# A change to a kernel

A Trainium2 kernel in raw Bass. Each change is traced through the code before it is run; then its result is given, and at the end why.

## The inputs

From the reference program:

~~~python
D_MODEL = 1024
BATCH = 1
SEQ = 512
DEPTH = 2
MEM_LEN = 256
GRID_W = 64
CHUNK = 128
Q_BLOCK = 128
EPS = 1e-6
GM_GROUPS = 4
GM_GROUP_DIM = 128
GM_WIDTH = GM_GROUPS * GM_GROUP_DIM
HEAD_DIM = 64
N_Q_HEADS = 8
N_KV_HEADS = 2
Q_PER_KV = N_Q_HEADS // N_KV_HEADS
ATT_WIDTH = N_Q_HEADS * HEAD_DIM
KV_WIDTH = N_KV_HEADS * HEAD_DIM
ROPE_THETA = 10000.0
MIX_WIDTH = GM_WIDTH + ATT_WIDTH
IN_WIDTH = 2 * GM_WIDTH + ATT_WIDTH + 2 * KV_WIDTH
SPLITS = (GM_WIDTH, 2 * GM_WIDTH, 2 * GM_WIDTH + ATT_WIDTH, 2 * GM_WIDTH + ATT_WIDTH + KV_WIDTH)
X_HEADS = 4
X_HEAD_DIM = D_MODEL // X_HEADS
N_EXPERTS = 16
EC_FACTOR = 2
EXPERT_FF = 1024
PLE_DIM = 256
N_EVEN = (DEPTH + 1) // 2
N_ODD = DEPTH // 2
RWKV_HEADS = 8
RWKV_HEAD_DIM = 64
RWKV_WIDTH = RWKV_HEADS * RWKV_HEAD_DIM
DECAY_RANK = 64
ICLR_RANK = 64
GATE_RANK = 128
RWKV_SHIFT_COLS = 3 * RWKV_WIDTH + DECAY_RANK + ICLR_RANK
RWKV_COLS = RWKV_SHIFT_COLS + GATE_RANK
RWKV_GN_EPS = 64e-5
HYENA_COLS = 3 * HYENA_WIDTH
def setup_inputs(seed=0):
    out = dict(first_inputs(seed))
    for name, value in second_inputs(seed + 1).items():
        if name != "x":
            out[name + "_2"] = value
    return out
def setup_inputs(seed=0):
    import zlib
    import numpy as np
    out = dict(_drawn_inputs(seed))
    spreads = {}
    factors = {'xattn_norm_g': 4.101,
     'mem_norm_g': 3.825,
     'rwkv_w_up_2': 2.758,
     'rwkv_a0_2': 6.008,
     'rwkv_ln_w_2': 8.0,
     'rwkv_ln_b_2': 8.0,
     'hy_f_freq_2': 2.73,
     'na_norm_2': 8.0,
     'na_q_g_2': 8.0,
     'na_k_g_2': 8.0,
     'na_rpb_2': 8.0,
     'ffn_norm_2': 4.071,
     'ffn_conv_b_2': 4.104,
     'ple_norm_2': 150.154}
    for name, (base, spread) in spreads.items():
        noise = np.random.default_rng([zlib.crc32(name.encode()), seed]).standard_normal(out[name].shape)
        drawn = base * np.exp(spread * noise) if base else spread * noise
        out[name] = jnp.asarray(drawn.astype(out[name].dtype))
    for name, factor in factors.items():
        out[name] = (out[name] * factor).astype(out[name].dtype)
    return out
~~~

## The kernel

This version passes the check below. Parts that the changes do not touch are left out, as marked.

~~~python
import math
from contextlib import ExitStack, contextmanager
import numpy as np
import concourse.bass as bass
from concourse import mybir
F32 = mybir.dt.float32
F32R = mybir.dt.float32r
U32 = mybir.dt.uint32
ALU = mybir.AluOpType
ACT = mybir.ActivationFunctionType
AX_X = mybir.AxisListType.X
P = 128
T = 512
D = 1024
KT = D // P
TT = T // P
BANK = 512
EPS = 1e-6
GRID_W = 64
MEM = 256
HEAD = 64
# ... lines 22 to 36 left out
        self.landed = [ctx.enter_context(nc.semaphore(f"weights_landed{i}")) for i in range(slots + lent)]
# ... lines 38 to 40 left out
        self.tiles = [tile[:, i, :] for i in range(slots)] + [None] * lent
# ... lines 42 to 48 left out
    def lend(self, tiles, until, at=0):
# ... lines 50 to 52 left out
        src, n = self.pieces[0]
        to, src = (a.rearrange("p (k n) -> p k n", n=n)[:, :, cols] for a in (self.tiles[0][:, 0:src.shape[1]], src))
# ... lines 55 to 83 left out
        src, cols = self.pieces[i]
# ... lines 85 to 88 left out
    made = 0
    def sbuf(self, ctx, name, shape, dtype=F32):
        self.made += 1
        return ctx.enter_context(self.nc.sbuf_tensor(f"{name}_{self.made}", shape, dtype))
# ... lines 93 to 102 left out
    def link(ins):
        count[0] += 1
        ins.then_inc(sem, 1)
        eng.wait_ge(sem, count[0])
        return ins
# ... lines 108 to 112 left out
    for _, h, _, n in piece_shapes(rows, cols, tall, wide):
# ... lines 114 to 123 left out
    def __init__(self, src, rows, outs_of, evac, engine, n_tok=T, gain=None, norm=None, made_by=None, wait_made=None,
                 lag=0, after=None, tall=KT, made_at=None, view=None):
        self.view = view or ((lambda a: a), (lambda a: a))
        self.staggered = False
        self.src, self.rows, self.outs_of, self.evac, self.engine = src, rows, outs_of, evac, engine
        self.n_tok, self.gain, self.norm, self.made_by, self.wait_made = n_tok, gain, norm, made_by, wait_made
        self.lag, self.after, self.tall, self.made_at = lag, after or {}, tall, made_at
        self.outs = [o for outs in outs_of for o in outs]
        self.bank, self.ordinal, self.whole, self.unit = ({} for _ in range(4))
class Norm:
    def __init__(self, src, tiles, inv_n, n_tok=T, by_token=False, gain=None, square_at=0, spread_at=0, root_at=None,
                 made_by=None, wait_made=None, keep=None, weight=None, eps=0):
        self.keep, self.weight, self.eps = keep, weight, eps
        self.src, self.tiles, self.inv_n, self.n_tok, self.by_token = src, list(tiles), inv_n, n_tok, by_token
# ... lines 138 to 151 left out
    def __init__(self, K, ctx, jobs, norms, sems, slots=9, banks=8):
        self.K, self.ring, self.jobs, self.norms, self.slots, self.banks = K, K.ring, jobs, norms, slots, banks
# ... lines 154 to 162 left out
        if any(n.keep is None for n in norms):
# ... lines 164 to 169 left out
        self.units, self.tiles, piece = [], [], self.ring.fed
# ... lines 171 to 198 left out
        block, holder = 0, [-1] * self.BLOCKS
        made = bank = lo = 0
# ... lines 201 to 235 left out
        self.squares = []
# ... lines 237 to 337 left out
        link = linker(act, self.alink)
# ... lines 339 to 382 left out
        link = linker(dve, self.dlink)
# ... lines 384 to 431 left out
        link = linker(pool, self.plink)
# ... lines 433 to 517 left out
        block, sems = ctx.enter_context(stage(nc, *Chain.SEMS, *names))
# ... lines 519 to 521 left out
        def _(sp):
            if first is not None:
                first(sp)
            K.ring.feed(sp, C.n_pieces)
            if then is not None:
                then(sp)
        @block.tensor
        def _(pe):
            C.tensor(pe)
        @block.scalar
        def _(act):
            C.scalar(act)
        @block.vector
        def _(dve):
            C.vector(dve)
        @block.gpsimd
        def _(pool):
            C.gpsimd(pool)
def spread_heads(pe, K, to, scale):
    for t in range(TT):
        for h in range(2):
            ins = pe.matmul(to[HALF * h:HALF * h + HALF, t * P:(t + 1) * P], scale[:, t, h:h + 1].to_broadcast([P, HALF]),
                            K.ident, start=True, stop=True)
    return ins
def sum_heads(pe, K, to, src):
    for t in range(TT):
        ins = pe.matmul(to[:, 2 * t:2 * t + 2], src[:, t * P:(t + 1) * P], K.ones_head[:, 0:P:HALF], start=True, stop=True)
    return ins
def head_norms(K, parts, fold=False, load=None):
# ... lines 551 to 553 left out
    QUAD, LANES = 4, 32
    quads = n // QUAD
    with ExitStack() as ctx:
# ... lines 557 to 559 left out
        block, (squared, summed, rooted, turned, inverse, spread, scaled) = ctx.enter_context(stage(
            nc, "squared", "squares_summed", "roots_ready", "roots_turned", "inverse_roots_ready", "roots_spread", "scaled"))
        SUMS, TURN, SPREAD = 0, 2, 4
        @block.sync
        def _(sp):
            if load is not None:
                load(sp)
            K.ring.feed(sp, 0)
# ... lines 568 to 629 left out
def attention(K, heads, n_keys, q_of, k_of, v_of, out_of, scale, window=False):
# ... lines 631 to 635 left out
    with ExitStack() as ctx:
# ... lines 637 to 639 left out
        st = K.sbuf(ctx, "softmax_stats", [P, 3, 4])
# ... lines 641 to 707 left out
        def _(dve):
            link = linker(dve, dlink)
            def row_max(i):
# ... lines 711 to 735 left out
        def _(act):
            def copy(i):
                act.wait_ge(turned, i + 1)
                h, qt = divmod(i, TT)
                if h >= 2 and qt == 0:
                    act.wait_ge(out_ready, n_d * (h - 1))
                act.copy(probT[:, h % 2, :, qt * P:(qt + 1) * P], ps_t(i).rearrange("p (s q) -> p s q", q=P))\
                    .then_inc(turned_kept, 1)
# ... lines 744 to 773 left out
def residual(K):
    return dict(evac=lambda i, dve, ps, link, r: dve.tensor_tensor(K.x[:, i, :], ps, K.x[:, i, :], ALU.add),
# ... lines 776 to 782 stand in the diff
    rows = lambda a: slice(HALF * a, HALF * a + HALF)
    beside = {0: ("rotate", 1), 2: ("gate", 0), 3: ("rotate", 2), 4: ("gate", 1), 5: ("gate", 2), 7: ("rotate", 3),
              8: ("gate", 3)}
    nth = {j: m for m, j in enumerate(sorted(beside))}
# ... lines 787 to 793 stand in the diff
        roots = K.sbuf(ctx, "head_roots", [P, 5, TT, 2])
        sq = K.sbuf(ctx, "gate_squares", [P, T])
        mix = K.sbuf(ctx, "mixed", [P, T])
# ... lines 797 to 816 stand in the diff
            K.ring.feed(sp, 0)
        @block.scalar
        def _(act):
            link = linker(act, alink)
            def gain(m):
                act.wait_ge(squared, m + 1)
                i = order[m]
                act.activation(qk[:, i, :], qk[:, i, :], ACT.Copy, scale=k_gain if i == KEY else q_gain).then_inc(scaled, 1)
            def exponential(j):
# ... lines 826 to 829 left out
                for a in range(2):
                    act.activation(prob[:, b, a, :], K.psum[:, 2 * (j % 2) + a, :], ACT.Exp, bias=st[:, b, 2 + a:3 + a],
                                   scale=q_root[:, 0, j // TT, j % TT, a:a + 1],
                                   accum_out=st[:, b, 4 + a:5 + a]).then_inc(exp_done, 1)
            def copy(j):
# ... lines 835 to 838 left out
                for a in range(2):
# ... lines 840 to 845 stand in the diff
                link(act.activation(sq[:, :], v[:, t, :], ACT.Square, accum_out=gs[:, 0, t:t + 1]))
# ... lines 847 to 855 stand in the diff
            for j in range(n):
                if j + 1 < n:
                    exponential(j + 1)
                copy(j)
        @block.tensor
        def _(pe):
            def sums(m):
                i = order[m]
                pe.wait_ge(squared, m + 1)
                sum_heads(pe, K, K.psum[:, SIDE, 2 * TT * i:2 * TT * (i + 1)], squares[:, i, :]).then_inc(summed, 1)
            def swap(i):
                pe.wait_ge(scaled, order.index(i) + 1)
                pe.matmul(K.psum[:, swap_bank(i), :], K.swap, qk[:, i, :], start=True, stop=True).then_inc(swapped, 1)
            def blend(g):
                if g == 0:
                    pe.wait_ge(gate_landed, 32)
                    pe.wait_ge(v_normed, TT)
                for t in range(TT):
                    ins = pe.matmul(K.psum[:, SIDE, t * P:(t + 1) * P], v[:, t, g * P:(g + 1) * P], ws[:, g, :],
                                    start=True, stop=True)
                ins.then_inc(mixed, 1)
# ... lines 877 to 894 left out
            def out(j):
# ... lines 896 to 900 left out
                if qt == 0 and p == 2:
                    pe.wait_ge(freed, 2 + len(beside))
# ... lines 903 to 910 left out
            ins.then_inc(values_turned, 1)
            sums(0)
            sums(1)
            swap(KEY)
            sums(2)
            swap(0)
# ... lines 917 to 936 stand in the diff
            link = linker(dve, dlink)
            for m, i in enumerate(order):
                dve.tensor_tensor(squares[:, i, :], qk[:, i, :], qk[:, i, :], ALU.mult).then_inc(squared, 1)
            def rotate(i, m):
                k = order.index(i)
                dve.wait_ge(scaled, k + 1)
                link(dve.tensor_tensor(part[:, 0, :], qk[:, i, :], tab[:, 0, :], ALU.mult))
                dve.wait_ge(swapped, k + 1)
                dve.tensor_tensor(part[:, 1, :], K.psum[:, swap_bank(i), :], tab[:, 1, :], ALU.mult).then_inc(freed, 1)
                dve.wait_ge(freed, m + 1)
# ... lines 947 to 951 left out
            def gate(g, m):
                dve.wait_ge(mixed, g + 1)
                dve.scalar_tensor_tensor(out=mix[:, :].rearrange("p (n i) -> p n i", n=TT),
                                         in0=K.psum[:, SIDE, :].rearrange("p (n i) -> p n i", n=TT),
                                         scalar=gate_gain[:, g:g + 1], in1=bs[:, g:g + 1, :].to_broadcast([P, TT, P]),
                                         op0=ALU.mult, op1=ALU.add).then_inc(freed, 1)
                dve.wait_ge(freed, m + 1)
                link(dve.tensor_tensor(u[:, g, :], u[:, g, :], mix[:, :], ALU.mult))
            def row_max(j):
                b = j % 3
                p, qt = divmod(j, TT)
                dve.wait_ge(scores, j + 1)
                link(dve.reduce_max(st[:, b, MAX], K.psum[:, 2 * (j % 2):2 * (j % 2) + 2, :], AX_X))
                dve.tensor_tensor(st[:, b, NMAX], st[:, b, MAX], q_root[:, 1, p, qt, :], ALU.mult).then_inc(nmax_ready, 1)
            def keep(p):
                dve.wait_ge(out_ready, p + 1)
                dve.tensor_copy(out_of(p), K.psum[:, OUT[p], :]).then_inc(out_kept, 1)
            dve.wait_ge(rope_landed, 16)
# ... lines 970 to 987 stand in the diff
                dve.wait_ge(exp_done, 2 * (j + 1))
                link(dve.reciprocal(st[:, b, INV], st[:, b, SUM]))
                for a in range(2):
                    dve.tensor_scalar(prob[:, b, a, :], prob[:, b, a, :], st[:, b, 6 + a:7 + a], None, ALU.mult)\
# ... lines 992 to 996 left out
                if j in beside:
                    what, i = beside[j]
                    (rotate if what == "rotate" else gate)(i, 2 + nth[j])
            keep(pairs - 1)
def first_half(K, l):
    nc = K.nc
    c = lambda name, n: K.cols(name, l, n)
    with ExitStack() as ctx:
        both = K.sbuf(ctx, "branches", [P, KT, T])
        u, att, o = both[:, 0:4, :], both[:, 4:8, :], both
        with ExitStack() as inner:
            qk = K.sbuf(inner, "qk", [P, 5, T])
            vv = K.sbuf(inner, "vv", [P, TT, P])
            q_root = K.sbuf(inner, "q_roots", [P, 2, 4, TT, 2])
# ... lines 1011 to 1016 stand in the diff
                    if i < 12:
# ... lines 1018 to 1023 left out
                def into(u_done):
# ... lines 1025 to 1028 left out
                    here = K.x_here if l == 0 else None
                    norm = Norm(stream(K), range(KT), 1.0 / D, by_token=True, spread_at=2, wait_made=here)
# ... lines 1031 to 1039 stand in the diff
            v = K.sbuf(inner, "v", [P, MEM // P, D])
            def keep_memory(i, eng, ps, link, r):
# ... lines 1042 to 1045 left out
            def around():
# ... lines 1047 to 1056 left out
                back = Job(lambda t: both[:, t, :], D, [columns_of(D)], tall=4, made_at=lambda t: 5 if t < 4 else 7,
# ... lines 1058 to 1065 left out
            attention(K, dict(n=4, k_pieces=2, d_pieces=2, d_width=P, out_base=lambda h_: 0), MEM,
# ... lines 1067 to 1069 left out
                      out_of=lambda h_, d: o[:, 2 * h_ + d, :], scale=(D // 4) ** -0.5)
        experts(K, l, o)
class Experts:
    GATE, UP, TURN, ROWS, MISC = 0, 1, 2, 3, 4
# ... lines 1074 to 1076 left out
        self.K, self.l, self.both, self.ring = K, l, both, K.ring
# ... lines 1078 to 1080 left out
        self.total = K.sbuf(ctx, "sum_of_squares", [P, T])
# ... lines 1082 to 1096 left out
    def project(self):
        K = self.K
# ... lines 1099 to 1127 left out
        def load(sp):
            sp.dma_start(self.router[:, :, :], K.dram["w_router"][self.l].rearrange("p (k e) -> p k e", e=N_EXPERTS))\
                .then_inc(self.landed, 16)
        chain(K, make, "tables_landed", "router_ready", "x_turned", "hi_kept", "lo_kept", first=load, slots=8, banks=5)
    def run(self):
        K, nc, ring = self.K, self.K.nc, self.K.ring
        NE, GROUP = N_EXPERTS, self.GROUP
        W = GROUP * CAP
        psum = K.psum
        with ExitStack() as ctx:
# ... lines 1138 to 1142 left out
            st = K.sbuf(ctx, "router_stats", [P, 6, TT])
# ... lines 1144 to 1171 left out
            def _(sp):
                sp.dma_start(places[:, :], K.dram["places"]).then_inc(landed, 16)
                ring.feed(sp, 6 * NE)
            @block.gpsimd
            def _(pool):
                pool.memset(ones_row[:, :], 1.0).then_inc(ones_made, 1)
                gain = K.cols("final_norm_g", 0, KT)
                pool.tensor_tensor(K.final_gain, gain, K.cols("mix_norm_2", 0, KT), ALU.mult).then_inc(columns_made, 1)
                pool.tensor_tensor(K.final_weight, gain, gain, ALU.mult).then_inc(columns_made, 1)
# ... lines 1181 to 1438 left out
        def _(sp):
            K.ring.feed(sp, 0)
            sp.wait_ge(K.rwkv_landed, 48)
        @block.gpsimd
        def _(pool):
            pool.memset(K.resets, 1.0).then_inc(made, 1)
            pool.wait_ge(made, 1)
            pool.memset(chunks(K.resets)[:, :, 0:1], 0.0).then_inc(made, 1)
            pool.wait_ge(made, 2)
# ... lines 1448 to 1461 left out
        def _(act):
            act.activation(sg[:, :], z[:, 13, :], ACT.Sigmoid).then_inc(alink, 1)
            for d in range(2):
                act.wait_ge(mixed, d + 1)
                act.activation(wa[0:HALF, d, :], wa[0:HALF, d, :], ACT.Tanh).then_inc(alink, 1)
# ... lines 1467 to 1469 left out
        self.K, self.hp, self.z, self.wa, self.lora, self.x, self.w, self.norms = K, hp, z, wa, lora, x, w, norms
# ... lines 1471 to 1473 left out
        self.bias = rest[:, 26 + hp:27 + hp]
        self.tiles = ((XM, 4 + hp), (XR, hp), (XV, 8 + hp))
# ... lines 1476 to 1478 left out
        self.scaled, self.mixed, self.proj, self.gates, self.csum = sems
    def part_2(self, sems):
        self.squared, self.keyed, self.factors, self.keys, self.made, self.ssum, self.rooted = sems
# ... lines 1482 to 1501 left out
        for a, (slot, bias) in enumerate(((XQ, "rwkv_w0_2"), (XA, "rwkv_a0_2"))):
# ... lines 1503 to 1506 left out
        back = (lambda a: a) if d == 0 else (lambda a: a[:, ::-1])
# ... lines 1508 to 1549 left out
        def _(sp):
            K.ring.feed(sp, 0)
        @block.tensor
        def _(pe):
            early.low_rank(pe, 0, 0)
            early.low_rank(pe, 1, 2)
            early.sums(pe, 4)
# ... lines 1557 to 1584 left out
    squares, products = ([w[d][:, i, :] for d in range(2)] for i in (AM, VAL))
# ... lines 1586 to 1593 left out
        def _(sp):
            K.ring.feed(sp, 0)
# ... lines 1596 to 1613 left out
        def _(act):
            link = linker(act, alink)
            for d in range(2):
                act.activation(gamma[d], C[d], ACT.Exp, scale=-DECAY).then_inc(exps, 1)
                act.activation(rho[d], C[d], ACT.Exp, scale=DECAY).then_inc(exps, 1)
            for d in range(2):
                act.wait_ge(turned, 2)
                link(act.copy(w[d][:, VT, :], K.psum[:, 1 + d, :]))
# ... lines 1622 to 1667 left out
        def _(sp):
            K.ring.feed(sp, 0)
# ... lines 1670 to 1686 left out
        def _(act):
            for i, (slot, _, _, _) in enumerate(ops):
                for d in range(2):
                    if by_act[i]:
                        act.wait_ge(ready, 2 * i + d + 1)
                        act.activation(w[d][:, slot, :], K.psum[:, 2 * (i % 4) + d, :], ACT.Copy,
                                       scale=-1.0 if slot == BTT else 1.0).then_inc(akept, 1)
# ... lines 1694 to 1713 left out
        def _(pool):
            pool.wait_ge(kept, 2)
            for d in range(2):
                pool.tensor_tensor(chunks(w[d][:, AM, :]), chunks(w[d][:, AT, :]), over_chunks(c64(K, M_LEVEL + 1)),
                                   ALU.mult).then_inc(masked, 1)
            pool.wait_ge(masked, 2)
# ... lines 1720 to 1730 left out
        def _(sp):
            K.ring.feed(sp, 0)
        @block.gpsimd
        def _(pool):
            for m in range(1, levels):
                for d in range(2):
                    pool.wait_ge(y_ready, 2 * (m - 1) + d + 1)
                    pool.tensor_tensor(chunks(w[d][:, AM, :]), chunks(w[d][:, AT, :]),
                                       over_chunks(c64(K, M_LEVEL + 1 + m)), ALU.mult).then_inc(masked, 1)
# ... lines 1740 to 1813 left out
        def _(sp):
            K.ring.feed(sp, 0)
        @block.gpsimd
        def _(pool):
            for d in range(2):
                pool.memset(state[d], 0.0).then_inc(zeroed, 1)
# ... lines 1820 to 1922 left out
def rwkv_finish(K, y, bonus, g_up, sg, tmp, gated):
    inv = 1.0 / HEAD
    with ExitStack() as ctx:
        scale = K.sbuf(ctx, "group_scales", [P, 4, TT, 2])
        block, (means, centred, var, root, inverse, spread, gates, dlink, squared, signal_gated) = ctx.enter_context(stage(
            K.nc, "means_ready", "centred", "variances_ready", "roots_ready", "inverse_roots_ready", "roots_spread",
            "gates_ready", "dve_link", "squared", "signal_gated"))
        @block.sync
        def _(sp):
            K.ring.feed(sp, 0)
# ... lines 1933 to 1946 left out
        def _(act):
            for t in range(4):
                act.wait_ge(centred, t + 1)
                act.activation(tmp[:, t, :], y[:, t, :], ACT.Square).then_inc(squared, 1)
            act.wait_ge(var, 4)
            act.activation(scale[:, :, :, :].rearrange("p i t h -> p (i t h)"), K.psum[:, 7, 0:8 * TT], ACT.Sqrt,
                           bias=K.eps[:, 1:2], scale=inv).then_inc(root, 1)
        @block.gpsimd
        def _(pool):
            v, x1 = gated
            for c in range(4):
                pool.tensor_tensor(v[:, c, :], v[:, c, :], x1[:, c, :], ALU.mult).then_inc(signal_gated, 1)
            pool.wait_ge(signal_gated, 4)
# ... lines 1960 to 1977 left out
def load_rwkv(K, spare, pack):
    def load(sp):
        sp.dma_start(pack[:, 0:NETWORK], K.dram["filter_network"]).then_inc(K.network_landed, 16)
        lora, g_up = spare[:, 0:2, :], spare[:, 2, :]
        sp.dma_start(lora[0:HALF, :, :], K.dram["rwkv_w_up_2"].rearrange("d r c -> r d c")).then_inc(K.rwkv_landed, 16)
        sp.dma_start(lora[HALF:P, :, :], K.dram["rwkv_a_up_2"].rearrange("d r c -> r d c")).then_inc(K.rwkv_landed, 16)
        sp.dma_start(g_up, K.dram["rwkv_g_up_2"]).then_inc(K.rwkv_landed, 16)
# ... lines 1985 to 1989 left out
        lora, g_up, K.resets = spare[:, 0:2, :], spare[:, 2, :], spare[:, 3, :]
# ... lines 1991 to 2010 left out
class Convolution:
    def __init__(self, K, ctx, w, b, to, n, first, centred, convolved):
        self.raw = K.sbuf(ctx, "before_convolution", [P, 3, T])
        self.w, self.b, self.to, self.n, self.first = w, b, to, n, first
# ... lines 2015 to 2024 left out
    def sides(self, m, dve, link):
        o, src = self.to(m), self.raw[:, m % 3, :]
        dve.wait_ge(self.centred, m + 1)
        link(dve.scalar_tensor_tensor(out=o[:, 1:T], in0=src[:, 0:T - 1], scalar=self.w[0][:, m:m + 1], in1=o[:, 1:T],
                                      op0=ALU.mult, op1=ALU.add))
        dve.scalar_tensor_tensor(out=o[:, 0:T - 1], in0=src[:, 1:T], scalar=self.w[2][:, m:m + 1],
                                 in1=o[:, 0:T - 1], op0=ALU.mult, op1=ALU.add).then_inc(self.convolved, 1)
# ... lines 2032 to 2038 left out
def filtered_signal(K, x0, v, pack, out):
    nc = K.nc
    with ExitStack() as ctx:
# ... lines 2042 to 2044 left out
        hid, arg = pack[:, NETWORK:NETWORK + T // 2], pack[:, NETWORK + T // 2:NETWORK + T]
# ... lines 2046 to 2053 stand in the diff
        even = K.sbuf(ctx, "even_sums", [P, 4, 512])
# ... lines 2055 to 2071 stand in the diff
        @block.sync
        def _(sp):
            for a in range(2):
                sp.dma_start(dft[:, a], K.dram["dft"][a].rearrange("(t p) f -> p t f", p=P)).then_inc(dft_landed, 16)
            sp.dma_start(decay[:, :, :], K.dram["decay"].rearrange("(t p) c -> p t c", p=P)).then_inc(decay_landed, 16)
            for a in range(2):
                sp.dma_start(idft[:, a], K.dram["idft"][a].rearrange("(t p) f -> p t f", p=P)).then_inc(idft_landed, 16)
            K.ring.feed(sp, 0)
        @block.tensor
        def _(pe):
            def network(i):
# ... lines 2083 to 2086 left out
                for h in range(2):
                    mine = slice(HALF * h, HALF * h + F_EMB) if i == 0 else half(h)
                    ins = pe.matmul(K.psum[half(h), NETWORK_BANK, 0:T // 2], ws[mine, i, :],
                                    feats[mine, :] if i == 0 else hid[mine, :], start=True, stop=True)
# ... lines 2091 to 2104 stand in the diff
                        ins = pe.matmul(pair(i, odd), dft[:, a, t, f * P:(f + 1) * P], src[:, t, :], start=j == 0, stop=j == 1)
                    ins.then_inc(ready, 1)
            def make_taps():
                pe.wait_ge(sines, 3)
                for n in range(8):
                    j, a, odd = n // 4, n // 2 % 2, n % 2
                    if n >= 3:
                        pe.wait_ge(decayed, n - 2)
                    pe.matmul(K.psum[:, TAP_BANK[n % 3], :], hid[half(odd), j * P:(j + 1) * P], w4[half(odd), a, :],
                              start=True, stop=True).then_inc(made, 1)
            def back(f, cs):
                for c in cs:
# ... lines 2117 to 2122 left out
                    if f == 1:
                        ins.then_inc(sums_ready, 1)
# ... lines 2125 to 2133 left out
            network(2)
            transform(1)
# ... lines 2136 to 2151 stand in the diff
        @block.scalar
        def _(act):
            def sine(i):
                act.wait_ge(reduced, i + 1)
                act.activation(hid, arg, ACT.Sin).then_inc(sines, 1)
            def keep_even(i):
                act.wait_ge(ready, 2 * i + 1)
# ... lines 2159 to 2192 stand in the diff
            def reduce(i):
                b = K.cols(f"hy_f_b{i + 1}_2", 0, 1)
                dve.wait_ge(product, i + 1)
                link(dve.tensor_scalar(arg, K.psum[:, NETWORK_BANK, 0:T // 2], b, K.cols("hy_f_freq_2", 0, 1),
                                       ALU.add, ALU.mult))
# ... lines 2198 to 2202 left out
            def split(i):
                of, f, a = transforms[i]
                dve.wait_ge(even_kept, i + 1)
                dve.wait_ge(ready, 2 * i + 2)
                dve.tensor_tensor(spec[:, f, of, a, 0, :], even[:, i % 4, :], pair(i, 1), ALU.add).then_inc(odd_kept, 1)
                dve.tensor_tensor(spec[:, f, of, a, 1, :], even[:, i % 4, :], pair(i, 1), ALU.subtract).then_inc(odd_kept, 1)
            def multiply(f, cols):
# ... lines 2210 to 2214 left out
                link(dve.tensor_tensor(sr, sr, si, ALU.add))
                link(dve.tensor_tensor(si, part[:, 0, :, cols], part[:, 1, :, cols], ALU.subtract))
# ... lines 2217 to 2243 stand in the diff
            multiply(0, slice(0, 512))
            split(6)
            split(7)
            dve.wait_ge(odd_kept, 16)
            for h in range(2):
                multiply(1, slice(256 * h, 256 * (h + 1)))
            dve.wait_ge(root, 1)
            link(dve.reciprocal(scale[:, 1, :], scale[:, 0, :]))
            dve.wait_ge(biased, 4)
            for c in range(4):
                dve.wait_ge(sums_ready, c + 1)
# ... lines 2255 to 2316 left out
def near_attention(K, q, k, v, table, landed, pairs=8):
# ... lines 2318 to 2322 left out
    with ExitStack() as ctx:
        prob = K.sbuf(ctx, "probs", [P, 4, 2, W])
        probT = K.sbuf(ctx, "probs_t", [P, 2, TT, 2, 2, P])
        st = K.sbuf(ctx, "softmax_stats", [P, 4, 6])
        block, (scores, dlink, biased, exp_done, prob_ready, turned, turned_kept, out_ready, out_kept) = ctx.enter_context(
            stage(nc, "scores_ready", "dve_link", "scores_biased", "exp_done", "probs_ready", "probs_turned", "turned_kept",
                  "output_ready", "output_kept"))
        SUM, INV = (slice(2 * i, 2 * i + 2) for i in (1, 2))
        @block.sync
        def _(sp):
            K.ring.feed(sp, 0)
            for p in range(2, pairs):
                sp.wait_ge(biased, 2 * TT * (p - 1))
                load_bias(K, sp, table, landed, p)
        @block.tensor
        def _(pe):
            def score(j):
# ... lines 2340 to 2342 left out
                for a in range(2):
                    tiles = k[rows(a), p, :].rearrange("p (s t) -> p s t", t=P)
# ... lines 2345 to 2420 left out
            def copy(j):
                p, qt = divmod(j, TT)
                act.wait_ge(turned, j + 1)
                if p >= 2 and qt == 0:
                    act.wait_ge(out_ready, p - 1)
                act.copy(probT[:, p % 2, qt].rearrange("p a s q -> p (a s q)"), K.psum[:, 4 + j % 2, :])\
                    .then_inc(turned_kept, 1)
# ... lines 2428 to 2435 left out
        landed = [ctx.enter_context(K.nc.semaphore(f"bias_landed{i}")) for i in range(2)]
# ... lines 2437 to 2442 left out
def second_block(K):
    nc = K.nc
    names = ("centred", "convolved", "gelu_done", "multiplied", "gate_done", "embedded")
    with ExitStack() as ctx:
# ... lines 2447 to 2477 left out
        def load(l, p):
            return lambda sp: sp.dma_start(p[:, :, :], K.dram["p_2"][l].rearrange("(k p) t -> p k t", p=P))\
                .then_inc(K.p_landed, 16)
        with ExitStack() as inner:
            p = K.sbuf(inner, "p", [P, 2, T])
            def keep_qkv(i, eng, ps, link, r):
                cut = lambda a: a.rearrange("p (c r) -> p c r", c=GRID_W)
                if i < 2 * KT:
                    root = by_rows(r[0])
# ... lines 2487 to 2493 left out
            def upto_attention(*sems):
                back = Job(lambda t: ya[:, t, :] if t < 4 else u[:, t, :], D, [feature(), feature()], **residual(K))
# ... lines 2496 to 2507 left out
        with ExitStack() as inner:
            p = K.sbuf(inner, "p", [P, 2, T])
            def upto_end(*sems):
                back = Job(lambda t: q[:, t, :], D, [feature(), feature()], **residual(K))
# ... lines 2512 to 2537 left out
def build(nc, dram, out):
    K = Core()
    K.nc, K.dram, K.out = nc, dram, out
    layout, n_cols = column_layout()
    with ExitStack() as ctx:
        K.psum = ctx.enter_context(nc.psum_tensor("psum", [P, 8, BANK], F32))
        K.x = ctx.enter_context(nc.sbuf_tensor("x", [P, KT, T], F32))
        const = ctx.enter_context(nc.sbuf_tensor("constants", [P, N_CONST * P], F32))
        cols = ctx.enter_context(nc.sbuf_tensor("columns", [P, n_cols], F32))
        eps = ctx.enter_context(nc.sbuf_tensor("eps", [P, 5], F32))
        final = ctx.enter_context(nc.sbuf_tensor("final_columns", [P, 2, KT], F32))
        K.final_gain, K.final_weight = final[:, 0, :], final[:, 1, :]
        K.ident, K.ones, K.ones_head, K.swap = (const[:, i * P:(i + 1) * P] for i in range(4))
        K.const = const
        K.eps = eps
# ... lines 2553 to 2555 left out
        K.cols = column
        K.network_landed = ctx.enter_context(nc.semaphore("filter_network_landed"))
        K.rwkv_landed = ctx.enter_context(nc.semaphore("rwkv_weights_landed"))
        x_landed = [ctx.enter_context(nc.semaphore(f"x_landed{t}")) for t in range(KT)]
        columns_landed = ctx.enter_context(nc.semaphore("columns_landed"))
        K.constants_landed, K.constants_awaited = ctx.enter_context(nc.semaphore("constants_landed")), False
# ... lines 2562 to 2565 left out
        K.x_here = x_here
        def x_tile(sp, t):
            sp.dma_start(K.x[:, t, :], dram["x"][t * P:(t + 1) * P, :]).then_inc(x_landed[t], 16)
        def load_rest(sp):
            for t in range(1, KT):
                x_tile(sp, t)
            K.ring.begin(sp, slice(P, SLOT_COLS))
            sp.dma_start(const[:, :], dram["constants"]).then_inc(K.constants_landed, 16)
            K.ring.feed(sp, 0)
            sp.dma_start(K.mem[:, :, :], dram["mem"].rearrange("(k p) t -> p k t", p=P)).then_inc(K.mem_landed, 16)
        K.load_rest = load_rest
        K.p_landed = ctx.enter_context(nc.semaphore("embedding_landed"))
        K.mem_landed = ctx.enter_context(nc.semaphore("memory_landed"))
        K.stored = ctx.enter_context(nc.semaphore("result_stored"))
        first_pieces, second_pieces = weight_pieces(dram)
        K.ring = Ring(nc, ctx, first_pieces + second_pieces, RING, RING_1 + LENT)
        with ExitStack() as first:
            more = first.enter_context(nc.sbuf_tensor("weight_ring_first", [P, RING_1, KT * SLOT_COLS], F32))
            K.ring.lend([more[:, i, :] for i in range(RING_1)], len(first_pieces))
            K.mem = K.sbuf(first, "memory", [P, KT, MEM])
            with stage(nc, "made") as (block, (made,)):
                @block.sync
                def _(sp):
                    sp.dma_start(cols[:, :], dram["columns"]).then_inc(columns_landed, 16)
                    x_tile(sp, 0)
                    K.ring.begin(sp, slice(0, P))
                @block.gpsimd
                def _(pool):
                    for i, v in enumerate((EPS, GN_EPS, 0.0, 1e-12, HEAD * EPS)):
                        pool.memset(eps[:, i:i + 1], v).then_inc(made, 1)
                    pool.wait_ge(made, 5)
# ... lines 2597 to 2599 left out
def weight_pieces(dram):
# ... lines 2601 to 2610 left out
    first, out = out, []
# ... lines 2612 to 2637 left out
def rope_tables():
# ... lines 2639 to 2684 left out
        put("k_norm_g", l, np.tile(a["k_norm_g"][l], 2))
# ... lines 2686 to 2698 left out
        first = np.clip(c - 8, 0, GRID_W - 16)
# ... lines 2700 to 2761 left out
~~~

## The check

Each version is built for the chip and then run in the instruction-level simulator with its race detector on. The run must end, and the outputs must be finite and agree with the reference within bounds. A version can fail by a data race, a semaphore race, a deadlock, NaN or inf, wrong values, a read of memory that it has not written, or a refusal by the build. The simulator fills memory that was never written with NaN and refuses most reads of bytes that still belong to an earlier tile.

## Change 1, to the kernel above

~~~diff
--- before.py
+++ after.py
@@ -776,7 +776,7 @@
                 engine=lambda i: "dve")
 def stream(K):
     return lambda k: K.x[:, k, :]
-def gate_and_attention(K, l, u, v, values, vv, qk, q_root, gate_gain, q_gain, k_gain, scale, out_of, pairs=4):
+def gate_and_attention(K, l, u, v, values, vv, qk, q_root, gate_gain, q_gain, k_gain, scale, out_of, tab, rope_landed, pairs=4):
     nc = K.nc
     n, KEY = pairs * TT, pairs
     order = (KEY,) + tuple(range(pairs))
@@ -787,7 +787,6 @@
     with ExitStack() as ctx:
         ws = K.sbuf(ctx, "spatial_weights", [P, 4, P])
         bs = K.sbuf(ctx, "spatial_bias", [P, 4, P])
-        tab = K.sbuf(ctx, "rope_tables", [P, 2, T])
         part = K.sbuf(ctx, "rope_parts", [P, 2, T])
         squares = K.sbuf(ctx, "head_squares", [P, 5, T])
         gs = K.sbuf(ctx, "gate_stats", [P, 3, TT])
@@ -797,20 +796,19 @@
         prob = K.sbuf(ctx, "probs", [P, 3, 2, T])
         probT = K.sbuf(ctx, "probs_t", [P, 2, 2, TT, T])
         st = K.sbuf(ctx, "softmax_stats", [P, 3, 8])
-        (block, (rope_landed, gate_landed, v_root, v_normed, mixed, values_turned, squared, summed, scaled, root, inverse,
+        (block, (gate_landed, v_root, v_normed, mixed, values_turned, squared, summed, scaled, root, inverse,
                  spread, swapped, freed, key_ready, rotated, dlink, alink, scores, nmax_ready, exp_done, prob_ready, turned,
                  turned_kept, out_ready, out_kept)) = ctx.enter_context(stage(
-                     nc, "rope_landed", "gate_landed", "v_root_ready", "v_normed", "mixed_ready", "values_turned",
+                     nc, "gate_landed", "v_root_ready", "v_normed", "mixed_ready", "values_turned",
                      "heads_squared", "heads_summed", "heads_scaled", "roots_ready", "inverse_roots_ready", "roots_spread",
                      "swapped", "side_bank_free", "key_ready", "queries_rotated", "dve_link", "act_link", "scores_ready",
                      "neg_max_ready", "exp_done", "probs_ready", "probs_turned", "turned_kept", "output_ready",
                      "output_kept"))
-        SIDE, VALUES, SWAP, OUT = 7, 6, {KEY: 4, 0: 5}, (6, 6, 7, 6)
+        SIDE, VALUES, SPREAD, SWAP, OUT = 7, 6, 2, {KEY: 4, 0: 5}, (6, 6, 7, 6)
         swap_bank = lambda i: SWAP.get(i, SIDE)
         MAX, NMAX, SUM, INV = (slice(2 * i, 2 * i + 2) for i in range(4))
         @block.sync
         def _(sp):
-            sp.dma_start(tab[:, :, :], K.dram["rope"].rearrange("(a p) t -> p a t", p=P)).then_inc(rope_landed, 16)
             sp.dma_start(ws[:, :, :], K.dram["gm_w_s"][l].rearrange("j (g i) -> j g i", g=4)).then_inc(gate_landed, 16)
             src = K.dram["gm_b_s"][l:l + 1, :].to_broadcast([P, 512])
             sp.dma_start(bs[:, :, :], src.rearrange("p (g i) -> p g i", g=4)).then_inc(gate_landed, 16)
@@ -840,6 +838,11 @@
                     ins = act.copy(probT[:, p % 2, a, :, qt * P:(qt + 1) * P],
                                    K.psum[:, 4 + a, :].rearrange("p (s q) -> p s q", q=P))
                 ins.then_inc(turned_kept, 1)
+            def head_roots(n_summed, tiles):
+                act.wait_ge(summed, n_summed)
+                act.activation(roots[:, tiles].rearrange("p i t h -> p (i t h)"),
+                               K.psum[:, SIDE, 2 * TT * tiles.start:2 * TT * tiles.stop], ACT.Sqrt, bias=K.eps[:, 0:1],
+                               scale=1.0 / HEAD).then_inc(root, 1)
             gain(0)
             gain(1)
             for t in range(TT):
@@ -847,9 +850,8 @@
             for m in range(2, 5):
                 gain(m)
             act.activation(gs[:, 1, :], gs[:, 0, :], ACT.Sqrt, bias=K.eps[:, 0:1], scale=1.0 / 512).then_inc(v_root, 1)
-            act.wait_ge(summed, 5)
-            act.activation(roots[:, :, :, :].rearrange("p i t h -> p (i t h)"), K.psum[:, SIDE, 0:10 * TT], ACT.Sqrt,
-                           bias=K.eps[:, 0:1], scale=1.0 / HEAD).then_inc(root, 1)
+            head_roots(1, slice(KEY, KEY + 1))
+            head_roots(5, slice(0, KEY))
             act.wait_ge(values_turned, 1)
             act.copy(vv[:, :, :], K.psum[:, VALUES, :].rearrange("p (t f) -> p t f", f=P))
             exponential(0)
@@ -917,20 +919,22 @@
             sums(3)
             sums(4)
             pe.wait_ge(inverse, 1)
-            spread_heads(pe, K, K.psum[:, SIDE, :], roots[:, KEY]).then_inc(spread, 1)
+            spread_heads(pe, K, K.psum[:, SPREAD, :], roots[:, KEY]).then_inc(spread, 1)
             pe.wait_ge(key_ready, 1)
             score(0)
             score(1)
             for j in range(n):
                 if j + 2 < n:
                     score(j + 2)
+                if j in beside:
+                    pe.wait_ge(freed, 2 + nth[j])
+                    if j == 0:
+                        pe.wait_ge(root, 2)
+                    what, i = beside[j]
+                    (swap if what == "rotate" else blend)(i)
                 turn(j)
                 if j:
                     out(j - 1)
-                if j in beside:
-                    pe.wait_ge(freed, 2 + nth[j])
-                    what, i = beside[j]
-                    (swap if what == "rotate" else blend)(i)
             out(n - 1)
         @block.vector
         def _(dve):
@@ -970,18 +974,20 @@
             rotate(KEY, 0)
             rotate(0, 1)
             dve.wait_ge(root, 1)
-            dve.reciprocal(roots[:, :, :, :], roots[:, :, :, :]).then_inc(inverse, 1)
-            dve.wait_ge(inverse, 1)
-            dve.tensor_scalar(q_root[:, 0], roots[:, 0:4], scale, None, ALU.mult)
-            link(dve.tensor_scalar(q_root[:, 1], roots[:, 0:4], -scale, None, ALU.mult))
-            dve.wait_ge(spread, 1)
-            dve.tensor_tensor(qk[:, KEY, :], qk[:, KEY, :], K.psum[:, SIDE, :], ALU.mult).then_inc(key_ready, 1)
-            row_max(0)
-            row_max(1)
+            dve.reciprocal(roots[:, KEY], roots[:, KEY]).then_inc(inverse, 1)
             dve.wait_ge(v_root, 1)
             link(dve.reciprocal(gs[:, 2, :], gs[:, 1, :]))
             for t in range(TT):
                 dve.tensor_scalar(v[:, t, :], v[:, t, :], gs[:, 2, t:t + 1], None, ALU.mult).then_inc(v_normed, 1)
+            dve.wait_ge(spread, 1)
+            dve.tensor_tensor(qk[:, KEY, :], qk[:, KEY, :], K.psum[:, SPREAD, :], ALU.mult).then_inc(key_ready, 1)
+            dve.wait_ge(root, 2)
+            dve.reciprocal(roots[:, 0:KEY], roots[:, 0:KEY]).then_inc(inverse, 1)
+            dve.wait_ge(inverse, 2)
+            dve.tensor_scalar(q_root[:, 0], roots[:, 0:KEY], scale, None, ALU.mult)
+            link(dve.tensor_scalar(q_root[:, 1], roots[:, 0:KEY], -scale, None, ALU.mult))
+            row_max(0)
+            row_max(1)
             dve.wait_ge(gate_landed, 32)
             for j in range(n):
                 b = j % 3
@@ -1011,6 +1017,12 @@
             with ExitStack() as short:
                 v = K.sbuf(short, "v", [P, TT, 512])
                 values = K.sbuf(short, "values", [P, T])
+                tab = K.sbuf(short, "rope_tables", [P, 2, T])
+                landed = ctx.enter_context(nc.semaphore(f"rope_landed{l}"))
+                def load(sp):
+                    if l == 0:
+                        K.load_rest(sp)
+                    sp.dma_start(tab[:, :, :], K.dram["rope"].rearrange("(a p) t -> p a t", p=P)).then_inc(landed, 16)
                 def evac(i, eng, ps, link, r):
                     if i < 4:
                         return eng.tensor_tensor(u[:, i, :], ps, r[0], ALU.mult)
@@ -1031,9 +1043,9 @@
                     return [Job(stream(K), D, [feature(), by_token(TT), feature(), feature(256)],
                                 evac, lambda i: "act" if 4 <= i < 12 else "dve", gain=c("mix_norm_g", KT), norm=norm,
                                 lag=2, after={"act": gelu}, wait_made=here)], [norm]
-                chain(K, into, "gelu_done", first=K.load_rest if l == 0 else None)
+                chain(K, into, "gelu_done", first=load)
                 gate_and_attention(K, l, u, v, values, vv, qk, q_root, c("gm_v_norm_g", 4), c("q_norm_g", 1),
-                                   c("k_norm_g", 1), HEAD ** -0.5, lambda p: att[:, p, :])
+                                   c("k_norm_g", 1), HEAD ** -0.5, lambda p: att[:, p, :], tab, landed)
         with ExitStack() as inner:
             q = K.sbuf(inner, "q", [P, KT, T])
             k = K.sbuf(inner, "k", [P, KT, MEM])
@@ -2046,8 +2058,8 @@
         turns = K.sbuf(ctx, "whole_turns", [P, T // 2])
         decay = K.sbuf(ctx, "decay", [P, TT, 512])
         taps = K.sbuf(ctx, "taps", [P, 2 * TT, 512])
-        squares = K.sbuf(ctx, "tap_squares", [P, 4, 512])
-        total = K.sbuf(ctx, "tap_square_sums", [P, 512])
+        squares = K.sbuf(ctx, "tap_squares", [P, 2 * TT, 512])
+        sums = squares[:, 0, :]
         st = K.sbuf(ctx, "signal_by_token", [P, TT, 512])
         dft, idft = K.sbuf(ctx, "dft_tables", [P, 2, TT, T // 2]), K.sbuf(ctx, "idft_tables", [P, 2, 2, T])
         spec = K.sbuf(ctx, "spectra", [P, 2, 2, 2, 2, 512])
@@ -2055,17 +2067,17 @@
         part = K.sbuf(ctx, "spectrum_parts", [P, 2, 2, 512])
         scale = K.sbuf(ctx, "filter_scale", [P, 2, 4])
         block, (dft_landed, idft_landed, decay_landed, turned, kept, product, reduced, sines, made, decayed, squared, added,
-                sides_made, ready, even_kept, odd_kept, products_made, summed, root, biased, sums_ready,
+                added_kept, folded, differed, ready, even_kept, odd_kept, products_made, summed, root, biased, sums_ready,
                 dlink) = ctx.enter_context(stage(
                     nc, "dft_landed", "idft_landed", "decay_landed", "signal_turned", "signal_kept", "product_ready",
                     "argument_reduced", "sine_ready", "taps_ready", "taps_decayed", "taps_squared", "squares_added",
-                    "sides_made", "sums_ready", "even_kept", "odd_kept", "products_made", "squares_summed", "root_ready",
+                    "squares_kept", "sides_added", "sides_subtracted", "sums_ready", "even_kept", "odd_kept", "products_made", "squares_summed", "root_ready",
                     "signal_biased", "result_ready", "dve_link"))
         SIGNAL, TAPS = 1, 0
         transforms = [(SIGNAL, f, a) for f in range(2) for a in range(2)] + [(TAPS, f, a) for f in range(2) for a in range(2)]
         half = lambda h: slice(HALF * h, HALF * h + HALF)
         pair = lambda i, odd: K.psum[:, 2 * (i % 2) + odd, :]
-        TAP_BANK, NETWORK_BANK = (4, 5, 6), 7
+        TAP_BANK, NETWORK_BANK, LANES, SUM_BANK = (4, 5, 6), 7, 32, 6
         def tap(n):
             j, a, odd = n // 4, n // 2 % 2, n % 2
             return a * TT + 2 * odd + j
@@ -2091,14 +2103,14 @@
                 ins.then_inc(product, 1)
             def transform(i):
                 of, f, a = transforms[i]
-                src = st if of == SIGNAL else taps[:, a * TT:(a + 1) * TT, :]
+                src = st if of == SIGNAL else (decay, taps[:, TT:, :])[a]
                 if i == 0:
                     pe.wait_ge(dft_landed, 32)
                     pe.wait_ge(kept, TT)
                 if i >= 2:
                     pe.wait_ge(odd_kept, 2 * (i - 1))
                 if of == TAPS:
-                    pe.wait_ge(sides_made, 4 * (a + 1))
+                    pe.wait_ge((folded, differed)[a], TT)
                 for odd in range(2):
                     for j in range(2):
                         t = 2 * odd + j
@@ -2136,16 +2148,22 @@
             make_taps()
             for i in range(2, 8):
                 transform(i)
-            pe.wait_ge(added, 8)
+            for m in range(8):
+                lane = m % 4
+                ins = pe.matmul(K.psum[LANES * lane:LANES * (lane + 1), NETWORK_BANK, :], K.ones[:, 0:LANES], squares[:, m, :],
+                                start=m < 4, stop=m >= 4)
+            ins.then_inc(added, 1)
+            pe.wait_ge(added_kept, 1)
             for c in range(4):
-                ins = pe.matmul(K.psum[:, NETWORK_BANK, c:c + 1], total[:, c * P:(c + 1) * P], K.ones[:, 0:1],
-                                start=True, stop=True)
+                ins = pe.matmul(K.psum[:, SUM_BANK, c:c + 1], sums[:, c * P:(c + 1) * P], K.ones[:, 0:1], start=True, stop=True)
             ins.then_inc(summed, 1)
             pe.wait_ge(idft_landed, 32)
+            pe.wait_ge(products_made, 1)
+            back(0, (2,))
             pe.wait_ge(odd_kept, 16)
-            pe.wait_ge(products_made, 1)
+            back(0, (0, 1))
             pe.wait_ge(root, 1)
-            back(0, range(4))
+            back(0, (3,))
             for h in range(2):
                 pe.wait_ge(products_made, h + 2)
                 back(1, (2 * h, 2 * h + 1))
@@ -2159,34 +2177,27 @@
                 if i >= 4:
                     act.wait_ge(odd_kept, 2 * (i - 3))
                 act.copy(even[:, i % 4, :], pair(i, 0)).then_inc(even_kept, 1)
+            sine(0)
             for t in range(TT):
                 act.wait_ge(turned, t + 1)
                 act.copy(st[:, t, :], K.psum[:, t, :]).then_inc(kept, 1)
-            sine(0)
             sine(1)
             keep_even(0)
             sine(2)
             keep_even(1)
             for n in range(8):
                 act.wait_ge(decayed, n + 1)
-                if n >= 4:
-                    act.wait_ge(added, n - 3)
-                act.activation(squares[:, n % 4, :], taps[:, tap(n), :], ACT.Square).then_inc(squared, 1)
+                act.activation(squares[:, n, :], taps[:, tap(n), :], ACT.Square).then_inc(squared, 1)
             for c in range(4):
                 act.activation(v[:, c, :], v[:, c, :], ACT.Copy, scale=K.cols("hy_bias_2", 0, 4)[:, c:c + 1])\
                     .then_inc(biased, 1)
             for i in range(2, 8):
                 keep_even(i)
+            act.wait_ge(added, 1)
+            act.copy(sums, K.psum[:, NETWORK_BANK, :]).then_inc(added_kept, 1)
             act.wait_ge(summed, 1)
-            act.activation(scale[:, 0, :], K.psum[:, NETWORK_BANK, 0:4], ACT.Sqrt, bias=K.eps[:, 0:1]).then_inc(root, 1)
-        @block.gpsimd
-        def _(pool):
-            pool.wait_ge(squared, 2)
-            pool.tensor_tensor(total[:, :], squares[:, 0, :], squares[:, 1, :], ALU.add).then_inc(added, 2)
-            for n in range(2, 8):
-                pool.wait_ge(squared, n + 1)
-                pool.wait_ge(added, n)
-                pool.tensor_tensor(total[:, :], total[:, :], squares[:, n % 4, :], ALU.add).then_inc(added, 1)
+            act.activation(scale[:, 0, :], K.psum[:, SUM_BANK, 0:4], ACT.Sqrt, bias=K.eps[:, 0:1], scale=1.0 / LANES)\
+                .then_inc(root, 1)
         @block.vector
         def _(dve):
             link = linker(dve, dlink)
@@ -2217,27 +2228,36 @@
                 first, second = spec[:, f, SIGNAL, :, 0, cols], spec[:, f, SIGNAL, :, 1, cols]
                 link(dve.tensor_tensor(spec[:, f, TAPS, :, 0, cols], first, second, ALU.add))
                 dve.tensor_tensor(spec[:, f, TAPS, :, 1, cols], first, second, ALU.subtract).then_inc(products_made, 1)
+            def taps_of(n):
+                dve.wait_ge(made, n + 1)
+                dve.tensor_tensor(taps[:, tap(n), :], K.psum[:, TAP_BANK[n % 3], :], decay[:, tap(n) % TT, :], ALU.mult)\
+                    .then_inc(decayed, 1)
+            def fold(t):
+                dve.tensor_tensor(decay[:, t, :], taps[:, t, :], taps[:, TT + t, :], ALU.add).then_inc(folded, 1)
             reduce(0)
             dve.wait_ge(sines, 1)
             reduce(1)
+            split(0)
             dve.wait_ge(sines, 2)
             reduce(2)
-            split(0)
             split(1)
             dve.wait_ge(decay_landed, 16)
-            for n in range(8):
-                dve.wait_ge(made, n + 1)
-                dve.tensor_tensor(taps[:, tap(n), :], K.psum[:, TAP_BANK[n % 3], :], decay[:, tap(n) % TT, :], ALU.mult)\
-                    .then_inc(decayed, 1)
-            dve.wait_ge(squared, 8)
+            for n in range(6):
+                taps_of(n)
+            dve.wait_ge(decayed, 4)
+            dve.wait_ge(squared, 3)
             link(dve.memset(taps[0:1, TT, :], 0.0))
-            for t in range(TT):
-                dve.tensor_tensor(taps[:, t, :], taps[:, t, :], taps[:, TT + t, :], ALU.add).then_inc(sides_made, 1)
+            fold(0)
+            fold(2)
+            taps_of(6)
+            taps_of(7)
+            dve.wait_ge(decayed, 8)
+            fold(1)
+            fold(3)
+            for m, t in enumerate((0, 2, 1, 3)):
+                dve.wait_ge(squared, (4, 4, 8, 8)[m])
+                dve.tensor_tensor(taps[:, TT + t, :], taps[:, TT + t, :], taps[:, t, :], ALU.subtract).then_inc(differed, 1)
             split(2)
-            for t in range(TT):
-                dve.wait_ge(sides_made, t + 1)
-                dve.scalar_tensor_tensor(out=taps[:, TT + t, :], in0=taps[:, TT + t, :], scalar=2.0, in1=taps[:, t, :],
-                                         op0=ALU.mult, op1=ALU.subtract).then_inc(sides_made, 1)
             for i in (3, 4, 5):
                 split(i)
             dve.wait_ge(odd_kept, 12)
~~~

### Trace

1. Hunks in diff order.
 - `gate_and_attention`: gains `tab, rope_landed`; its own `tab` buffer, rope DMA and semaphore go. `SPREAD` = bank 2 is new.
 - Scalar: `head_roots(1, slice(KEY, KEY+1))` then `head_roots(5, slice(0, KEY))` replace one Sqrt over bank `SIDE` (7).
 - Tensor: the key spread goes to bank 2; the `beside` work moves ahead of `turn(j)`, with `root` 2 awaited at j=0.
 - Vector: reciprocals split, `inverse` reaches 2; `v_normed` work moves earlier.
 - `first_half`: allocates `tab` and semaphore `rope_landed{l}`; `load` feeds `chain`.
 - `filtered_signal`: `squares` grows to 8 tiles, `total` and the pool block go, `sums` aliases tile 0; `folded`, `differed`, `added_kept` are new; lane matmuls into bank 7, sums into bank 6; `back` order and vector tap order change.

2. Is `tab` filled before use? `load` issues the rope DMA with `.then_inc(landed, 16)`; the vector queue keeps `dve.wait_ge(rope_landed, 16)` ahead of `rotate(KEY, 0)`. `tab` belongs to `short`, which also spans `gate_and_attention`, so a DMA crossing the stage boundary still has its destination. At l=0 `K.load_rest(sp)` is still called. The semaphore handling at context exit is left out. Closed on the printed lines.

3. Key roots. `sums(m)` writes bank 7, columns `2 * TT * i` to `2 * TT * (i + 1)`. m=0: i=4, columns 32:40. m=1..4: i=0..3, columns 0:8, 8:16, 16:24, 24:32. The first head_roots reads 32:40 and the second 0:32, so no column is read before its own sum. Values are right. The removed form waited `summed` 5 before any read; the new first read waits only `summed` 1.

4. Can the tensor engine be writing bank 7 during that first read? Its queue is `sums(0) sums(1) swap(KEY) sums(2) swap(0) sums(3) sums(4)`, then `pe.wait_ge(inverse, 1)`. The waits inside are `squared` m+1 and `scaled` 1 and 2; none depends on the first `root` increment. The scalar queue has gains 0 to 4, the squares of `v`, the `v_root` Sqrt, then `act.wait_ge(summed, 1)`. Gain 4 waits `squared` 5, a vector increment, which says nothing about `sums(4)` being finished. So `sums(1)` to `sums(4)` are unordered with the read of columns 32:40.

5. Does the difference in columns save it? The Trainium skill's PSUM page says a tensor write and a scalar read of one bank and quadrant collide even at disjoint columns, and that guarding must be by bank and quadrant, not by address. Both accesses span all 128 partitions of bank 7, so all four quadrants are shared. The usual timing favours the sums being over (the scalar engine has about nine long activations first), but `swap(KEY)` and `swap(0)`, whole 512-column matmuls, precede `sums(3)`, and nothing closes the gap. This is an unordered bank conflict.

6. Rest of the root work. The vector inverts `roots[:, KEY]`, `inverse`=1, and the tensor engine spreads to bank 2. The vector reads it, then `key_ready`; `score(1)`, which uses banks 2 and 3, waits `key_ready`. Closed. The second Sqrt waits `summed` 5; the next bank 7 writer, `swap(1)` at j=0, waits `root` 2. The second reciprocal gives `inverse` 2, awaited before `q_root` is formed, and `link` completes before `row_max`.

7. Does the move of `beside` deadlock? j=0: `freed` 2 comes from the two early rotations. j=2 waits `freed` 3 from the vector's j=0 rotation, which needs only the `swap(1)` already issued. j=8 waits `freed` 8 from the vector's j=7 work. `out(8)` is issued at j=9 and waits `freed` 9, from j=8. No wait points at later work.

8. Filter taps. `tap(n)` for n=0..7 is 0, 2, 4, 6, 1, 3, 5, 7. After six taps, `decayed` 4 covers tiles 0, 2, 4, 6 and `squared` 3 covers tile 4 before the memset. `fold(0)` overwrites decay 0, last read at n=2; `fold(2)` overwrites decay 2, last read at n=3. `taps_of(6)` and `(7)` read decay 1 and 3, still intact; folds 1 and 3 follow `decayed` 8. Make_taps at n=7 needs `decayed` 5, available. The old `2*b - (a+b)` equals the new `b - a`; squares of b tiles 4 and 6 are done at `squared` 4, of 5 and 7 at 8. Closed.

9. Who orders the lane matmuls after the eight squares, now that the pool waits are gone? `transform(5)` waits `differed` 4, and the last `differed` follows `squared` 8. Bank 7 was last read by `reduce(2)`, before sine 3, which `make_taps` awaits. Lanes 0 to 3 write quadrants 0 to 3; m=0..3 start, m=4..7 accumulate on the same quadrant, which is the zero region. Output starts 0, 32, 64, 96 are legal.

10. Is the total scaled properly? Each lane repeats its sum 32 times, so the ones product is 32 times the total, and `scale=1.0 / LANES` undoes it. The `sums` write over tile 0 follows `added`, the last matmul; the tensor engine reads it after `added_kept`. Bank 6 was last read by tap 5, ordered through `folded`. The bank numbers in `back` are left out, so its new order cannot be checked against bank 6.

11. Sine first on the scalar queue: `reduce(0)` needs only `product` 1; the tensor lines that place `network(0)` are left out. Split 0 needs `keep_even(0)`, after sine 1, and `reduce(2)` follows, ahead of sine 2: no cycle is visible. Both stage lists in the filter have 24 entries and agree in order. Space grows by 6 KiB in the filter, and the total cannot be formed.

12. Weighing: the filter and the loop orders close on the printed lines. The open place is `act.wait_ge(summed, n_summed)` with 1 while `sums(1)` to `sums(4)` still write bank 7. Bytes are disjoint, so the values would survive in a byte-wise view, but the bank is shared and no wait orders the two. A PSUM bank conflict is the forecast, with doubt left because the sums probably finish first in time.

Verdict before the run: it fails with a data race (chance of passing: 42 in 100).

### Result

The version failed with a data race.

~~~text
PsumBankConflict: PSUM bank conflict (core 0): Activation READ(psum) and the earlier PE WRITE(psum) both use PSUM bank 7, partitions 0-31, and nothing orders them: the earlier instruction is PE instruction #459 and engine Activation is only synchronized with PE instructions through #441.
Prior Instruction I-977 :  PE Matmult out=[dt.float32@psum_set+3614:[[4096, 128], [1, 2]]] in=[dt.float32@constants_set+256:[[1280, 128], [64, 2]], dt.float32@head_squares_21_set+1920:[[2560, 128], [1, 128]]] start_tensor_calc=True stop_tensor_calc=True tile_size=(128, 128) tile_position=(0, 0)  update:S[heads_summed]++1
Current Instruction I-827 : ACT Activation wait:S[heads_summed]>=1 out=[dt.float32@head_roots_23_set+32:[[40, 128], [1, 8]]] in=[dt.float32@psum_set+3616:[[4096, 128], [1, 8]], dt.float32@eps_set:[[5, 128], [1, 1]], 0.015625, 0] func=ActivationFunctionType.Sqrt  update:S[roots_ready]++1
~~~

## Trying a fix

Steps 4 and 5 found this: Activation's first `head_roots` Sqrt, waiting only `heads_summed` 1, reads bank 7 with nothing ordering it after the write by PE #459, synchronized merely through #441. Giving the key's sums bank `SPREAD` leaves bank 7 to the queries and keeps the early key root.

~~~diff
--- before.py
+++ after.py
@@ -842,5 +842,6 @@
                 act.wait_ge(summed, n_summed)
                 act.activation(roots[:, tiles].rearrange("p i t h -> p (i t h)"),
-                               K.psum[:, SIDE, 2 * TT * tiles.start:2 * TT * tiles.stop], ACT.Sqrt, bias=K.eps[:, 0:1],
+                               K.psum[:, SPREAD if tiles.start == KEY else SIDE,
+                                      2 * TT * tiles.start:2 * TT * tiles.stop], ACT.Sqrt, bias=K.eps[:, 0:1],
                                scale=1.0 / HEAD).then_inc(root, 1)
             gain(0)
@@ -865,5 +866,6 @@
                 i = order[m]
                 pe.wait_ge(squared, m + 1)
-                sum_heads(pe, K, K.psum[:, SIDE, 2 * TT * i:2 * TT * (i + 1)], squares[:, i, :]).then_inc(summed, 1)
+                sum_heads(pe, K, K.psum[:, SPREAD if i == KEY else SIDE, 2 * TT * i:2 * TT * (i + 1)],
+                          squares[:, i, :]).then_inc(summed, 1)
             def swap(i):
                 pe.wait_ge(scaled, order.index(i) + 1)
~~~

The key read in bank 2 follows `summed` 1; the next bank 2 write, the spread, follows `root` 1 and `inverse` 1. The query read follows `summed` 5, and `swap(1)` waits `root` 2. No space or count changes. The larger risk is hidden in the filter: `back(0, (2,))` now runs before `root`, and its bank stands on a left-out line, so it may meet the read of bank 6. Chance of passing: 73 in 100.

The patched version stopped with an error in the simulator.

~~~text
RuntimeError: Attempt to update semaphore #250 decays_taken but uncleared and last updated by rope_landed1
~~~

### A second try, on top of the first

The PSUM message is gone, and a fault that it hid now shows. The message says that an update of semaphore #250, now `decays_taken`, met a number last updated by `rope_landed1` and not cleared. Change 1 set this off: it takes `rope_landed{l}` from `nc.semaphore` inside `first_half` instead of among the names of `stage`. The rope DMA leaves 16 in it, and the context's exit frees the number with that count. `stage` likely clears the names that it hands out. A repair needs a semaphore that outlives both stages and is never handed out again. One made in `build`, beside `rwkv_weights_landed`, supplies it. Its count runs on, so layer 0 must wait for 16 and layer 1 for 32.

~~~diff
--- before.py
+++ after.py
@@ -973,5 +973,5 @@
                 dve.wait_ge(out_ready, p + 1)
                 dve.tensor_copy(out_of(p), K.psum[:, OUT[p], :]).then_inc(out_kept, 1)
-            dve.wait_ge(rope_landed, 16)
+            dve.wait_ge(rope_landed, 16 * (l + 1))
             rotate(KEY, 0)
             rotate(0, 1)
@@ -1021,5 +1021,5 @@
                 values = K.sbuf(short, "values", [P, T])
                 tab = K.sbuf(short, "rope_tables", [P, 2, T])
-                landed = ctx.enter_context(nc.semaphore(f"rope_landed{l}"))
+                landed = K.rope_landed
                 def load(sp):
                     if l == 0:
@@ -2579,4 +2579,5 @@
         K.network_landed = ctx.enter_context(nc.semaphore("filter_network_landed"))
         K.rwkv_landed = ctx.enter_context(nc.semaphore("rwkv_weights_landed"))
+        K.rope_landed = ctx.enter_context(nc.semaphore("rope_landed"))
         x_landed = [ctx.enter_context(nc.semaphore(f"x_landed{t}")) for t in range(KT)]
         columns_landed = ctx.enter_context(nc.semaphore("columns_landed"))
~~~

The number is no longer freed before the end, so no later stage can inherit its count. Layer 1 starts its DMA after layer 0's wait for 16 has passed, and waits for 32. One semaphore more is held through the second block, and the count is likely to fit. The filter has perhaps not run yet: the bank that `back(0, (2,))` writes before `root` stands on a left-out line and remains the main doubt. Chance of passing: 75 in 100.

The patched version passed the check.

The pass confirms both repairs together: the key's sums in bank `SPREAD`, and a rope semaphore made once in `build` with a count that runs on. It does not confirm either patch alone, and the patched version was not run on a chip. That `stage` clears its names was a guess at left-out lines. The second try's "A repair needs" is too strict: the message complains of a number reused uncleared, so clearing the count before the number is freed would answer it too. Both faults are cured without an added wait. The change keeps its early key root and early rope load, and one semaphore is held to the end.

## Why change 1 failed

Two rules decide the case. The first is on the Trainium skill's PSUM page: two engines on one bank and quadrant need an order between them, whatever the columns. Before the change, the one Sqrt waited `summed` 5, and that protected bank 7.

The second shows in the second run: a semaphore's number must not be updated by a new owner with an old count still in it. Before the change, the rope count was one of the names given to `stage`.

A chip would be at risk from the first fault too: the page measured `PSUM_COLLISION` and mostly wrong reads when the accesses overlap in time. Whether they would overlap here was not run.

The trace in hindsight. Step 4 decided the first fault, and step 5 supplied the bank rule.

Step 2 missed the second. It noted that the semaphore handling at context exit is left out, yet ended "Closed on the printed lines"; the second run shows that the handling was not closed. Step 12's one "open place" is therefore also false.

Step 7 is false in "needs only the `swap(1)` already issued". In the printed vector loop, `dve.wait_ge(exp_done, 2 * (j + 1))`, which is 2 at j=0, stands before the rotation, and `rotate(1, …)` also waits `scaled` 3. These come from work already issued or independent, so no deadlock follows.

Step 10 left the banks of `back` open, and step 11 the place of `network(0)` and the space total. Step 12's "the filter and the loop orders close on the printed lines" is therefore false for the filter. The patches touch no line of the filter and add no SBUF tile, so the pass of the patched version settles these for the check.

To carry over. When one wait on a group of PSUM writes is split so that an early reader starts after the first, check whether the remaining writes go to the reader's bank and quadrants; disjoint columns do not separate them. When a semaphore leaves the list that a stage manages, check who clears its count before its number is used again.
